# A change to a kernel

A Trainium2 kernel in Tile. Each change is traced through the code before it is run; then its result is given, and at the end why.

## The inputs

From the reference program:

~~~python
D_MODEL = 2048
BATCH = 1
SEQ = 1024
DEPTH = 1
DEC_BATCH = 8
DEC_SEQ = 16
PAST_LEN = 1024
CHUNK = 64
Q_BLOCK = 128
D_MIX = D_MODEL
D_POOL = D_MIX // 2
POOL_WINDOWS = (2, 4, 8, 16)
N_POOL_GROUPS = len(POOL_WINDOWS)
POOL_GROUP = D_POOL // N_POOL_GROUPS
POOL_HIST = max(POOL_WINDOWS) - 1
N_HEADS = 8
D_NOPE = 128
D_ROPE = 64
D_V = 128
D_MLA = N_HEADS * D_V
Q_RANK = D_MODEL // 4
KV_RANK = D_MODEL // 8
D_PLE = 256
ROPE_THETA = 10000.0
EPS = 1e-6
ATTN_SCALE = (D_NOPE + D_ROPE) ** -0.5
NEG_INF = -1e30
D_IN = 2 * D_POOL + Q_RANK + KV_RANK + D_ROPE + D_MLA
SPLIT_IDX = (D_POOL, 2 * D_POOL, 2 * D_POOL + Q_RANK, 2 * D_POOL + Q_RANK + KV_RANK,
             2 * D_POOL + Q_RANK + KV_RANK + D_ROPE)
kernel_name = 'hymba_pool_mla_streaming_step'
_drawn_inputs = setup_inputs
def setup_inputs(seed: int = 0) -> dict:
    key = jax.random.key(seed)
    ks = jax.random.split(key, 32)
    f32 = jnp.float32
    def nrm(k, shape, scale=1.0):
        return jax.random.normal(k, shape, f32) * scale
    def gain(k, n):
        return 1.0 + 0.1 * jax.random.normal(k, (DEPTH, n), f32)
    return {
        'x_prompt': nrm(ks[0], (BATCH, SEQ, D_MODEL)),
        'x_sample': nrm(ks[1], (DEC_BATCH, DEC_SEQ, D_MODEL)),
        'cache_ckv': nrm(ks[2], (DEPTH, DEC_BATCH, PAST_LEN, KV_RANK)),
        'cache_krope': nrm(ks[3], (DEPTH, DEC_BATCH, PAST_LEN, D_ROPE)),
        'state_pool': nrm(ks[4], (DEPTH, DEC_BATCH, POOL_HIST, D_POOL)),
        'p_prompt': nrm(ks[5], (DEPTH, BATCH, SEQ, D_PLE)),
        'p_sample': nrm(ks[6], (DEPTH, DEC_BATCH, DEC_SEQ, D_PLE)),
        'norm_g': gain(ks[7], D_MODEL),
        'w_in': nrm(ks[8], (DEPTH, D_MODEL, D_IN), D_MODEL ** -0.5),
        'q_norm_g': gain(ks[9], Q_RANK),
        'w_uq': nrm(ks[10], (DEPTH, Q_RANK, N_HEADS * (D_NOPE + D_ROPE)), Q_RANK ** -0.5),
        'kv_norm_g': gain(ks[11], KV_RANK),
        'w_ukv': nrm(ks[12], (DEPTH, KV_RANK, N_HEADS * (D_NOPE + D_V)), KV_RANK ** -0.5),
        'q_nope_g': gain(ks[13], D_NOPE),
        'q_rope_g': gain(ks[14], D_ROPE),
        'k_nope_g': gain(ks[15], D_NOPE),
        'k_rope_g': gain(ks[16], D_ROPE),
        'w_pool': nrm(ks[17], (DEPTH, N_POOL_GROUPS, POOL_GROUP, POOL_GROUP), POOL_GROUP ** -0.5),
        'pool_scale': gain(ks[18], D_POOL),
        'w_out': nrm(ks[19], (DEPTH, D_MIX, D_MODEL), D_MIX ** -0.5),
        'ple_norm_g': gain(ks[20], D_MODEL),
        'w_ple_gate': nrm(ks[21], (DEPTH, D_MODEL, D_MODEL), D_MODEL ** -0.5),
        'b_ple_gate': nrm(ks[22], (DEPTH, D_MODEL), 0.01),
        'w_ple': nrm(ks[23], (DEPTH, D_PLE, D_MODEL), D_PLE ** -0.5),
    }
def setup_inputs(seed=0):
    import zlib
    import numpy as np
    out = dict(_drawn_inputs(seed))
    spreads = {}
    factors = {'cache_ckv': 3.057,
     'cache_krope': 5.722,
     'q_norm_g': 8.0,
     'q_nope_g': 8.0,
     'q_rope_g': 8.0,
     'k_nope_g': 8.0,
     'ple_norm_g': 3.262,
     'b_ple_gate': 53.412}
    for name, (base, spread) in spreads.items():
        noise = np.random.default_rng([zlib.crc32(name.encode()), seed]).standard_normal(out[name].shape)
        drawn = base * np.exp(spread * noise) if base else spread * noise
        out[name] = __import__('jax').numpy.asarray(drawn.astype(out[name].dtype))
    for name, factor in factors.items():
        out[name] = (out[name] * factor).astype(out[name].dtype)
    return out
~~~

## The kernel

This version passes the check below. Parts that the changes do not touch are left out, as marked.

~~~python
from contextlib import ExitStack
import concourse.bass as bass
from concourse import mybir
F32 = mybir.dt.float32
F32R = mybir.dt.float32r
I32 = mybir.dt.int32
AF = mybir.ActivationFunctionType
ALU = mybir.AluOpType
AX = mybir.AxisListType
PSUM = bass.MemoryType.PSUM
DRAM = bass.MemoryType.DRAM
D = 2048
SEQ = 1024
NB = 8
NS = 16
NTOK = SEQ + NB * NS
P = 128
# ... lines 18 to 23 stand in the diff
DR = 64
QR = 512
KVR = 256
EPS = 1e-6
SCALE = (DN + DR) ** -0.5
NEG = -1e30
RSQRT_SEED = 1597463007.0
WKC = 4
GAINS = (("norm_g", KT), ("ple_norm_g", KT), ("q_norm_g", 4), ("kv_norm_g", 2), ("b_ple_gate", KT), ("pool_scale", 8),
         ("q_nope_g", 1), ("k_nope_g", 1))
class K:
    def __init__(self, tc, io):
        self.tc, self.nc, self.io = tc, tc.nc, io
        self.n = 0
        self.queue = []
    def later(self, gen):
        if next(gen, self) is not self:
            self.queue.append(gen)
    def tick(self):
        self.queue = [g for g in self.queue if next(g, self) is not self]
    def name(self, s):
        self.n += 1
        return f"{s}_{self.n}"
    def t(self, pool, shape, tag, dt=F32, **kw):
        return pool.tile(shape, dt, tag=tag, name=self.name(tag), **kw)
    def split(self, hi, lo, src, scale=None, eng=None):
        nc = self.nc
        eng = eng or nc.vector
        if scale is None:
            nc.scalar.activation(hi, src, AF.Copy)
            eng.tensor_tensor(lo, src, hi, ALU.subtract)
        else:
            nc.scalar.activation(hi, src, AF.Copy, scale=scale)
            eng.scalar_tensor_tensor(lo, src, scale, hi, ALU.mult, ALU.subtract)
    def mm3(self, out, sh, sl, mh, ml, start, stop):
        mm = self.nc.tensor.matmul
        mm(out, sh, mh, start=start, stop=False)
        mm(out, sl, mh, start=False, stop=False)
        self.last = mm(out, sh, ml, start=False, stop=stop)
    def rsqrt(self, pool, y, v, tag):
        ve = self.nc.vector
        shape = list(y.shape)
        a = self.t(pool, shape, tag + "a")
        ve.tensor_scalar(y.bitcast(I32), v.bitcast(I32), -0.5, RSQRT_SEED, ALU.mult, ALU.add)
        for _ in range(3):
            ve.tensor_tensor(a[:], y, y, ALU.mult)
            ve.scalar_tensor_tensor(a[:], a[:], -0.5, v, ALU.mult, ALU.mult)
            ve.scalar_tensor_tensor(y, a[:], 1.5, y, ALU.add, ALU.mult)
    def spread(self, pool, ps, out, r):
        nc = self.nc
        n = r.shape[1]
        rb = self.t(pool, [P, n, P], "sq")
        nc.vector.tensor_copy(rb[:], r[:].unsqueeze(2).to_broadcast([P, n, P]))
        for j in range(n):
            nc.tensor.transpose(ps[:, j * P:(j + 1) * P], rb[:, j, :], self.ident[:])
        nc.scalar.activation(out[:], ps[:, :n * P], AF.Copy)
def load_w(k, wp, src, chunks=range(KT // WKC), scales=None, bufs=5):
    nc = k.nc
    out = {}
    for c in chunks:
        raw = k.t(wp, [P, WKC, P], "wraw", bufs=3)
        nc.sync.dma_start(raw[:], src[:, c * WKC:(c + 1) * WKC, :])
        hi = k.t(wp, [P, WKC, P], "wh", F32R, bufs=bufs)
        lo = k.t(wp, [P, WKC, P], "wl", F32R, bufs=bufs)
        if scales is None:
            k.split(hi[:], lo[:], raw[:])
        else:
            for j in range(WKC):
                kt = c * WKC + j
                k.split(hi[:, j, :], lo[:, j, :], raw[:, j, :], scales[:, kt:kt + 1])
        out[c] = (hi, lo)
    return out
def project(k, ps, w, xh, xl, kts=range(KT)):
    for i, kt in enumerate(kts):
        hi, lo = w[kt // WKC]
        j = kt % WKC
        k.mm3(ps, hi[:, j, :], lo[:, j, :], xh[:, i, :], xl[:, i, :], i == 0, i == len(kts) - 1)
def phase1(k, sc):
    tc, nc, io = k.tc, k.nc, k.io
    es, left = ExitStack(), ExitStack()
    ap = [left.enter_context(tc.tile_pool(name="p1a", bufs=1, reuse_waits="tile")),
          es.enter_context(tc.tile_pool(name="p1b", bufs=1, side="right", reuse_waits="tile"))]
    wp = es.enter_context(tc.tile_pool(name="p1w", bufs=1, side="right", reuse_waits="tile"))
    rp = es.enter_context(tc.tile_pool(name="p1r", bufs=1, side="right", reuse_waits="tile"))
    mp = es.enter_context(tc.tile_pool(name="p1m", bufs=1, space=PSUM, reuse_waits="tile"))
    xh, xl = zip(*[[k.t(ap[t > 0], [P, KT, TB], f"A{t}{x}", F32R) for x in "hl"] for t in range(NT)])
    R = [k.t(rp, [P, TB], f"R{t}") for t in range(NT)]
# ... lines 111 to 116 left out
    def weights(kind, ct):
        if kind != "kr":
            return load_w(k, wp, io["w_in"][ct])
        out = []
        for c in range(KT // WKC):
            raw = k.t(wp, [P, WKC, DR], "wraw", bufs=3)
            nc.sync.dma_start(raw[:], io["w_kr"][:, c * WKC:(c + 1) * WKC, :])
            hl = k.t(wp, [P, WKC, P], "wh", F32R, bufs=5)
            k.split(hl[:, :, :DR], hl[:, :, DR:], raw[:])
            out.append(hl)
        return out
    k.ones = k.t(k.cp, [P, P], "ones")
# ... lines 129 to 131 left out
    with tc.tile_pool(name="p1x", bufs=1, side="right", reuse_waits="tile") as xp:
# ... lines 133 to 144 left out
    def row_factor(xp, t, j):
        part, v, r = stats[t]
# ... lines 147 to 177 left out
    def gated(pool, kind, n, t, w):
        ps = mm_bank()
        project(k, ps[:, :TB], w, xh[t], xl[t])
        k.tick()
        ev = k.t(pool, [P, TB], "ev", bufs=3)
# ... lines 183 to 185 left out
    with tc.tile_pool(name="p1c", bufs=1, side="right", reuse_waits="tile") as lp:
# ... lines 187 to 189 left out
        acc = {}
        for i, (kind, ct) in enumerate(cts[:7]):
            w, wn = (w0 if i == 0 else wn), weights(*cts[i + 1])
            for t in range(NT):
# ... lines 194 to 206 left out
                first = ct in (20, 16)
                last = ct in (21, 19)
                n = ct - (20 if kind == "ckv" else 16)
                ev = k.t(lp, [P, TB], "ev", bufs=3)
# ... lines 211 to 215 left out
                else:
                    sq = k.t(lp, [P, TB], "sq")
# ... lines 218 to 221 left out
        for i in range(2):
            w, wn = wn, weights(*cts[8 + i])
            for t in range(NT):
                gated(lp, "gp", i, t, w)
    with tc.tile_pool(name="p1p", bufs=1, side="right", reuse_waits="tile") as pp:
# ... lines 227 to 229 left out
        late = None
        for i, (kind, ct) in enumerate(cts[9:]):
            w, wn = wn, weights(*(cts[10 + i] if 10 + i < len(cts) else ("gm", 22)))
            for t in range(NT):
# ... lines 234 to 238 left out
                if late:
                    pool.mix(*late)
                    late = None
# ... lines 242 to 244 left out
                late = (ct // 2, t) if ct % 2 else None
        w, wn = wn, weights("gm", 23)
# ... lines 247 to 250 left out
    gp = es.enter_context(tc.tile_pool(name="p1g", bufs=1, side="right", reuse_waits="tile"))
    for i in range(1, 8):
        w, wn = wn, weights("gm", 23 + i) if i < 7 else None
# ... lines 254 to 261 left out
    nc, io = k.nc, k.io
# ... lines 263 to 275 left out
def rope_key(k, lp, aux_bank, ps, R, kc, ks, t, sc):
# ... lines 277 to 284 left out
    hl = k.t(lp, [P, 3, P], "krhl")
# ... lines 286 to 297 left out
    sl = slice(3 * t, 3 * t + 3)
# ... lines 299 to 309 left out
class Pool:
    def __init__(self, k, pp, aux_bank, inv, sc):
        self.k, self.pp, self.aux, self.inv, self.sc = k, pp, aux_bank, inv, sc
        self.d = {}
        self.prev = None
    def weights(self, g):
        k, pp = self.k, self.pp
        raw = k.t(pp, [P, 2, 256], "pwraw")
        k.nc.sync.dma_start(raw[:], k.io["w_pool"][g])
        self.wh = k.t(pp, [P, 2, 256], "pwh", F32R)
        self.wl = k.t(pp, [P, 2, 256], "pwl", F32R)
        k.split(self.wh[:], self.wl[:], raw[:])
    def window(self, u, n, out, w, lead=()):
        k, pp, nc = self.k, self.pp, self.k.nc
        L = n + HIST
        shape = [P] + list(lead) + [L]
# ... lines 326 to 337 left out
    def tile(self, ct, t, ps, R):
        k, pp, nc, io, sc = self.k, self.pp, self.k.nc, self.k.io, self.sc
        g, c2 = divmod(ct, 2)
        w = 2 << g
        d = k.t(pp, [P, TB], f"d{c2}", bufs=3 if c2 == 0 else 1)
        self.d[c2, t] = d
        n = TB if t < NT - 1 else SEQ - TB * (NT - 1)
        u = k.t(pp, [P, HIST + n], "u", bufs=2)
        if t == 0:
            nc.gpsimd.memset(u[:, :HIST], 0.0)
        else:
            nc.gpsimd.tensor_copy(u[:, :HIST], self.prev[:, TB:TB + HIST])
        self.prev = u
        nc.vector.tensor_tensor(u[:, HIST:], ps[:, :n], R[:, :n], ALU.mult)
        s = self.window(u[:], n, d[:, :n], w)
        if t == 0:
            m = w - 1
            x = k.t(pp, [P, 16], "head")
            nc.vector.tensor_tensor(x[:, :m], s[:, HIST:HIST + m], self.inv[:, :m], ALU.mult)
            nc.vector.tensor_tensor(d[:, :m], x[:, :m], u[:, HIST:HIST + m], ALU.subtract)
        if t == NT - 1:
            nc.sync.dma_start(io["npool"][ct][:, 0, :], u[:, n:n + HIST])
            us = k.t(pp, [P, NB, HIST + NS], "us")
            nc.sync.dma_start(us[:, :, :HIST], io["state_pool"][ct])
            nc.vector.tensor_tensor(us[:, :, HIST:], ps[:, n:TB].rearrange("p (b s) -> p b s", b=NB),
                                    R[:, n:].rearrange("p (b s) -> p b s", b=NB), ALU.mult)
            self.window(us[:], NS, d[:, n:].rearrange("p (b s) -> p b s", b=NB), w, (NB,))
            nc.sync.dma_start(io["npool"][ct][:, 1:, :], us[:, :, NS:])
    def mix(self, g, t):
        k, pp, nc, sc = self.k, self.pp, self.k.nc, self.sc
        hl = []
# ... lines 369 to 373 left out
        for o in range(2):
            n = 2 * g + o
            gate = k.t(pp, [P, TB], "ev", bufs=3)
            nc.sync.dma_start(gate[:], sc["gp"][t][:, n, :])
            ps = self.aux()
            sl = slice(o * P, (o + 1) * P)
# ... lines 380 to 384 left out
    nc, io, cp = k.nc, k.io, k.cp
# ... lines 386 to 392 left out
    k.ident = k.t(cp, [P, P], "ident")
class Embed:
    def __init__(self, k, es, sc, banks, bufs=2):
        self.k, self.sc, self.banks, self.bufs = k, sc, banks, bufs
        self.at = None
        self.pl = es.enter_context(k.tc.tile_pool(name="p5a", bufs=1, side="right", reuse_waits="tile"))
        self.pp = es.enter_context(k.tc.tile_pool(name="p5p", bufs=1, space=PSUM, reuse_waits="tile"))
    def block(self, t, cts=range(KT), bank=None):
        k, nc, io, pl = self.k, self.k.nc, self.k.io, self.pl
        if t != self.at:
            self.at = t
            self.ph = k.t(pl, [P, 2, TB], "h", F32R)
            self.pl_ = k.t(pl, [P, 2, TB], "l", F32R)
            for c in range(2):
                raw = k.t(pl, [P, TB], "raw")
                nc.scalar.dma_start(raw[:], io["pT"][t][:, c, :])
                k.split(self.ph[:, c, :], self.pl_[:, c, :], raw[:])
        for ct in cts:
            raw = k.t(pl, [P, 2, P], "wraw", bufs=4)
            nc.scalar.dma_start(raw[:], io["w_ple"][ct])
            wh = k.t(pl, [P, 2, P], "wh", F32R, bufs=self.bufs)
            wl = k.t(pl, [P, 2, P], "wl", F32R, bufs=self.bufs)
            k.split(wh[:], wl[:], raw[:])
            ps = bank() if bank and ct % 3 else k.t(self.pp, [P, 512], "p", bufs=self.banks)
            for c in range(2):
                k.mm3(ps[:, :TB], wh[:, c, :], wl[:, c, :], self.ph[:, c, :], self.pl_[:, c, :], c == 0, c == 1)
            ev = k.t(pl, [P, TB], "ev", bufs=2)
            nc.vector.tensor_copy(ev[:], ps[:, :TB])
            nc.scalar.dma_start(self.sc["ple"][t][:, ct, :], ev[:])
class Shared:
    def __init__(self, k):
        self.left = ExitStack()
        pl = self.left.enter_context(k.tc.tile_pool(name="mid", bufs=1, reuse_waits="tile"))
        self.wkh = k.t(pl, [P, 2, H * DN], "wkh", F32R)
        self.wkl = k.t(pl, [P, 2, H * DN], "wkl", F32R)
    def late(self, k, es):
        pr = es.enter_context(k.tc.tile_pool(name="midr", bufs=1, side="right", reuse_waits="tile"))
# ... lines 430 to 436 left out
def phase2(k, sc, sh, fill):
    tc, nc, io = k.tc, k.nc, k.io
    NQ = H * NS
    es = ExitStack()
    pl = es.enter_context(tc.tile_pool(name="p2a", bufs=1, reuse_waits="tile"))
    def bank(tag):
        return k.t(pp, [P, 512], tag, bufs=5 if tag == "pb" else 2)
    def raw_w(shape, src):
        raw = k.t(pl, shape, "raw", bufs=2)
        nc.sync.dma_start(raw[:], src)
        return raw
    def latent(nm, j, n, g, sfx="", bufs=2):
        t, cols = blk(j)
        pool = pl if nm == "ckv" and not sfx else pq
        raw = k.t(pool, [P, n, P], "raw" + nm + sfx, bufs=bufs if nm == "ckv" else 1)
# ... lines 452 to 456 left out
        hi = k.t(pool, [P, n, P], nm + "h" + sfx, F32R, bufs=bufs)
        lo = k.t(pool, [P, n, P], nm + "l" + sfx, F32R, bufs=bufs)
# ... lines 459 to 464 left out
    def load_kv(c):
        sl = slice((c % 2) * 512, (c % 2 + 1) * 512)
# ... lines 467 to 475 left out
    def inv_norms(*xs):
        v = k.t(pw, [P, len(xs), H], f"v{len(xs)}", bufs=2)
        r = k.t(pw, [P, len(xs), H], f"r{len(xs)}", bufs=2)
        for i, x in enumerate(xs):
            dim = x.shape[2]
            sq = k.t(pw, [P, H, dim], "sq")
# ... lines 482 to 494 left out
    def keys(j):
        ch, cl, _ = ckv[j]
        kn = k.t(pw, [P, H, DN], "kn")
        vv = k.t(pw, [P, H, DN], "vv")
        for c in range(4):
            ps = bank("pb")
            w = (wk, wv)[c // 2]
            sl = slice((c % 2) * 512, (c % 2 + 1) * 512)
# ... lines 503 to 505 left out
            src = ps[:].rearrange("p (h d) -> p h d", h=4)
# ... lines 507 to 522 left out
    def queries(j):
        ch, cl, _ = cq[j]
# ... lines 525 to 557 left out
    def hl(tag, shape, src):
        hi, lo = k.t(pw, shape, tag + "h", F32R), k.t(pw, shape, tag + "l", F32R)
        k.split(hi[:], lo[:], src)
        return hi, lo
    def latent_queries(g, q):
        w = hl("sw", [P, 4, KVR], raw_w([P, 4, KVR], io["w_kT"][:, 4 * g:4 * g + 4, :])[:])
        for rt in range(2):
            ps = k.t(pp, [P, 4, P], "pb", bufs=5)
            rs = slice(rt * P, (rt + 1) * P)
# ... lines 567 to 571 left out
    def own_keys(c8):
# ... lines 573 to 585 left out
        for c in range(2):
            ps = bank("pb")
            sl = slice(c * 512, (c + 1) * 512)
            for rt in range(2):
                k.mm3(ps[:], ch[:, rt, :], cl[:, rt, :], wk[0][:, rt, sl], wk[1][:, rt, sl], rt == 0, rt == 1)
            sq = k.t(pw, [P, 4, DN], "sq")
# ... lines 592 to 613 left out
        raw = k.t(pl, [P, H, P], "raw", bufs=2)
# ... lines 615 to 619 left out
    pp = es.enter_context(tc.tile_pool(name="p2p", bufs=1, space=PSUM, reuse_waits="tile"))
    pq = es.enter_context(tc.tile_pool(name="p2c", bufs=1, reuse_waits="tile"))
    pw = es.enter_context(tc.tile_pool(name="p2b", bufs=1, reuse_waits="tile"))
    cq = {8: latent("cq", 8, 4, k.q_norm_g)}
    wq = [(k.t(pq, [P, 4, TB], f"wqh{g}", F32R), k.t(pq, [P, 4, TB], f"wql{g}", F32R)) for g in range(4)]
    for g in range(4):
        for i in range(2):
            sl = slice(2 * i, 2 * i + 2)
# ... lines 628 to 636 left out
    def query_steps(j):
        _, qn, qr = queries(j)
# ... lines 639 to 648 left out
    def run(gen):
        k.tick()
        k.later(gen)
# ... lines 652 to 673 left out
def out_units(k, pl, pp, wp, sc):
    nc, io = k.nc, k.io
    mix = [(k.t(pl, [P, 8, TB], f"M{t}h", F32R), k.t(pl, [P, 8, TB], f"M{t}l", F32R)) for t in range(NT)]
    def fill(t, cs):
        for c in cs:
            raw = k.t(pl, [P, TB], "mraw", bufs=6)
            nc.sync.dma_start(raw[:], sc["mixp"][t][:, c, :])
            k.split(mix[t][0][:, c, :], mix[t][1][:, c, :], raw[:], eng=(nc.gpsimd, nc.vector)[c % 2])
    state = {"last": False}
    def units():
        w = load_w(k, wp, io["w_out"][0], range(2), bufs=4)
        for ct in range(KT):
            wn = load_w(k, wp, io["w_out"][ct + 1], range(2), bufs=4) if ct + 1 < KT else None
# ... lines 687 to 696 left out
def attend_prompt(k, sc):
    tc, nc, io = k.tc, k.nc, k.io
    es, left = ExitStack(), ExitStack()
    pl = left.enter_context(tc.tile_pool(name="p3a", bufs=1, reuse_waits="tile"))
# ... lines 701 to 703 left out
    def rope_keys():
        for t in range(NT):
# ... lines 706 to 708 left out
            sl = slice(t * TB, t * TB + n)
            k.split(krh[:, sl], krl[:, sl], raw[:, :n], eng=nc.gpsimd)
    def load(h, f):
        cols = slice(f * HW, (f + 1) * HW)
        eng = nc.gpsimd
        def pair(tag, src, shape):
            raw = k.t(pl, shape, "raw", bufs=4)
            nc.sync.dma_start(raw[:], src)
            hi = k.t(pl, shape, tag + "h", F32R, bufs=3)
            lo = k.t(pl, shape, tag + "l", F32R, bufs=3)
            k.split(hi[:], lo[:], raw[:], eng=eng)
            return hi, lo
        q = pair("q", sc["qT"][h][:, cols], [P, HW])
        kk = pair("k", sc["kT"][h][:, cols], [P, HW])
        raw = k.t(pl, [P, HW], "raw", bufs=4)
        for i in range(2):
            nc.sync.dma_start(raw[i * DR:(i + 1) * DR, :], sc["qrT"][h][:, cols])
        st = k.t(pl, [P, HW], "stk", F32R, bufs=3)
        nc.scalar.activation(st[:], raw[:], AF.Copy)
        eng.tensor_tensor(st[DR:, :], raw[DR:, :], st[DR:, :], ALU.subtract)
        v = pair("v", sc["v"][h][:, f * 4:(f + 1) * 4, :], [P, 4, DN])
        return q, kk, st, v
    class Head:
        def __init__(self, h, first):
            self.h = h
            self.parts = [first]
            self.pts = {}
            self.gate = k.t(wl, [P, SEQ], "gate")
            self.out = k.t(wl, [P, SEQ], "out")
            for t in range(NT):
                n = min(TB, SEQ - t * TB)
                nc.sync.dma_start(self.gate[:, t * TB:t * TB + n], sc["gm"][t][:, h, :n])
# ... lines 741 to 761 left out
        def turn(self, j, e):
            qq = slice((j % 2) * P, (j % 2 + 1) * P)
            for c in range(0, j + 1, 4):
                n = min(4, j + 1 - c)
                if (j // 2, c) not in self.pts:
                    self.pts[j // 2, c] = [k.t(wl, [P, 4, 256], f"pt{x}", F32R, bufs=3) for x in "hl"]
                pth, ptl = self.pts[j // 2, c]
                tp = k.t(pp, [P, 4, P], "t", bufs=2)
                for x in range(n):
                    nc.tensor.transpose(tp[:, x, :], e[:, (c + x) * P:(c + x + 1) * P], k.ident[:])
                nc.scalar.activation(pth[:, :n, qq], tp[:, :n, :], AF.Copy)
                nc.vector.tensor_tensor(ptl[:, :n, qq], tp[:, :n, :], pth[:, :n, qq], ALU.subtract)
        def values(self, i):
            o = k.t(pp, [P, 256], "o", bufs=1)
            last = 2 * i + 1
            for kt in range(last + 1):
                vh, vl = self.parts[kt // 4][3]
                pth, ptl = self.pts[i, kt // 4 * 4]
                qq = slice(P if kt == last else 0, 256)
                x = kt % 4
                k.mm3(o[:, qq], vh[:, x, :], vl[:, x, :], pth[:, x, qq], ptl[:, x, qq], kt == 0, kt == last)
            w = slice(i * 256, (i + 1) * 256)
            nc.vector.tensor_tensor(self.out[:, w], o[:], self.gate[:, w], ALU.mult)
            if i == 3:
                for t in range(NT):
                    n = min(TB, SEQ - t * TB)
                    nc.sync.dma_start(sc["mixm"][t][:, self.h, :n], self.out[:, t * TB:t * TB + n])
    part = load(0, 0)
    rope_keys()
    yield
    wp = es.enter_context(tc.tile_pool(name="w", bufs=1, side="right", reuse_waits="tile"))
    fs = ExitStack()
    fp = fs.enter_context(tc.tile_pool(name="p3f", bufs=1, side="right", reuse_waits="tile"))
    pp = fs.enter_context(tc.tile_pool(name="p3p", bufs=1, space=PSUM, reuse_waits="tile"))
    wl = left.enter_context(tc.tile_pool(name="p3b", bufs=1, reuse_waits="tile"))
    fill, units, state = out_units(k, fp, pp, wp, sc)
    late = None
    for h in range(H):
        hd = Head(h, part)
        for j in range(8):
            e = hd.scores(j)
            if h == 0 and j < 6:
                fill(j // 2, range(j % 2 * 4, j % 2 * 4 + 4))
            if late:
                late[0].values(late[1])
                late = None
            if j == 0:
                hd.parts.append(load(h, 1))
            if j == 4 and h + 1 < H:
                part = load(h + 1, 0)
            if j > (2 if h == 0 else 4 if h == H - 1 else 1):
                next(units, None)
            hd.turn(j, e)
            if j % 2:
# ... lines 816 to 827 stand in the diff
    t, o = divmod(j, TB // P)
    return t, slice(o * P, (o + 1) * P)
def attend_samples(k, sc, sh, between, fill):
    tc, nc, io = k.tc, k.nc, k.io
    es = ExitStack()
    bp = es.enter_context(tc.tile_pool(name="p4w", bufs=1, side="right", reuse_waits="tile"))
    kp = tc.tile_pool(name="p4k", bufs=1, reuse_waits="tile")
    kb = kp.__enter__()
    pp = es.enter_context(tc.tile_pool(name="p4p", bufs=1, space=PSUM, reuse_waits="tile"))
    NQ = H * NS
    NK = 9
    HK = 4
    KW = 448
    wkh, wkl, qp, qr, lnew, cnw = sh.wkh, sh.wkl, sh.qp, sh.qr, sh.lnew, sh.cnw
    def heads(a):
        return a.rearrange("p (h s) -> p h s", s=NS)
    def queries(b):
        m = m3[b % 2]
        k.split(m[0][:, :, P:], m[1][:, :, P:], qp[:, :, b, :])
        qhl = k.t(kb, [P, 2 * NQ], "qhl", F32R, bufs=2)
        k.split(qhl[:, :NQ], qhl[:, NQ:], qr[:, b, :])
        return m, qhl
    def keys(b, f):
        cols = slice(f * HK * P, (f + 1) * HK * P)
        raw = k.t(kb, [P, 2, HK * P], "raw", bufs=2)
# ... lines 853 to 855 left out
        k.split(ch[:], cl[:], raw[:], eng=nc.gpsimd if b + f else nc.vector)
        kraw = k.t(kb, [P, HK * P], "kraw", bufs=2)
        for i in range(2):
            nc.sync.dma_start(kraw[i * DR:(i + 1) * DR, :], io["cache_krT"][b][:, cols])
        ks = k.t(kb, [P, HK * P], "ks", F32R, bufs=2)
        nc.scalar.activation(ks[:], kraw[:], AF.Copy)
        nc.vector.tensor_tensor(ks[DR:, :], kraw[DR:, :], ks[DR:, :], ALU.subtract)
        return ch, cl, ks
    def scores(b, f, l, q, ch, cl, ks):
# ... lines 865 to 867 left out
        for j in range(HK):
            c = slice(j * P, (j + 1) * P)
# ... lines 870 to 879 left out
            sq = k.t(kb, [P, H * DN], "sq", bufs=2)
# ... lines 881 to 891 left out
        eng = nc.vector if b == NB - 1 and f else nc.gpsimd
        eng.tensor_tensor(lv, lv, ls[:, :, NQ:2 * NQ], ALU.add)
        eng.tensor_tensor(lv, lv, ls[:, :, 2 * NQ:], ALU.add)
    def weigh(b, l):
# ... lines 896 to 923 left out
        rs = k.t(bp, [P, 1], "rsum")
# ... lines 925 to 928 left out
        for rt in range(2):
            nc.tensor.transpose(a[:, rt, :], on[:, rt * P:(rt + 1) * P], k.ident[:])
        for rt in range(2):
            nc.vector.tensor_copy(pv[:, rt, :, b, :], heads(a[:, rt, :]))
    first = keys(0, 0)
    pv = k.t(bp, [P, 2, H, NB, NS], "pv")
    m3 = [[k.t(kb, [P, 2, P + NQ], f"m3{x}{i}", F32R) for x in "hl"] for i in range(2)]
# ... lines 936 to 938 left out
    cn = [[k.t(bp, [P, HK, KVR + 2], f"cn{x}{i}", F32R) for x in "hl"] for i in range(3)]
    for pair in cn:
        for tl, v in zip(pair, (1.0, 0.0)):
            nc.scalar.activation(tl[:, :, KVR:], k.ones[:, :2 * HK].rearrange("p (a b) -> p a b", b=2), AF.Copy, scale=v)
    pend = None
    for b in range(NB):
        q = queries(b)
        l = k.t(bp, [P, NK, NQ], "l", bufs=2)
        for f in range(2):
            scores(b, f, l, q, *(keys(b, f) if b + f else first))
# ... lines 949 to 954 left out
    yield
    weigh(*pend)
    with tc.issue_after(sh.last.ins):
        fill(lambda: k.t(pp, [P, 3, 512], "k", bufs=2)[:, 0, :])
    gate = k.t(bp, [P, H, P], "gate")
    nc.sync.dma_start(gate[:], sc["gm"][NT - 1][:, :, TB - P:])
    for g in range(4):
        raw = k.t(bp, [P, 2, 2 * DN], "raw", bufs=2)
        nc.sync.dma_start(raw[:], io["w_kv"][:, :, 1024 + g * 256:1280 + g * 256])
        wvh = k.t(bp, [P, 2, 2 * DN], "wvh", F32R, bufs=3)
        wvl = k.t(bp, [P, 2, 2 * DN], "wvl", F32R, bufs=3)
        k.split(wvh[:], wvl[:], raw[:])
        ps = k.t(pp, [P, 3, 512], "k", bufs=2)[:, 0, :2 * P].rearrange("p (a q) -> p a q", a=2)
        for i in range(2):
            h = 2 * g + i
            hs = slice(i * DN, (i + 1) * DN)
            ph = k.t(bp, [P, 2, NB * NS], "ph", F32R, bufs=2)
            pl_ = k.t(bp, [P, 2, NB * NS], "pl", F32R, bufs=2)
            k.split(ph[:], pl_[:], pv[:, :, h, :, :].rearrange("p r b s -> p r (b s)"))
            for rt in range(2):
                k.mm3(ps[:, i, :], wvh[:, rt, hs], wvl[:, rt, hs], ph[:, rt, :], pl_[:, rt, :], rt == 0, rt == 1)
        gs = gate[:, 2 * g:2 * g + 2, :]
        nc.vector.tensor_tensor(gs, ps, gs, ALU.mult)
# ... lines 978 to 1065 stand in the diff
    sc = {}
    for n, w in (("ckv", 2), ("cq", 4), ("gp", 8), ("gm", 8), ("mixp", 8), ("mixm", 8), ("hp", KT), ("ple", KT)):
        a = sc[n + "_all"] = k.t(dp, [P, w, NTOK], n)
# ... lines 1069 to 1075 stand in the diff
    sc["qrT"] = k.t(dp, [H, DR, NTOK], "qrT")
    return sc
def layer(tc, io):
    k = K(tc, io)
    with tc.tile_pool(name="dram", bufs=1, space=DRAM) as dp, tc.tile_pool(name="const", bufs=1) as cp:
        sc = scratch(dp, k)
        k.cp = cp
        first = phase1(k, sc)
        next(first)
        shared = Shared(k)
        with ExitStack() as es:
            proj = phase2(k, sc, shared, lambda: embed.block(0, range(16)))
            next(proj)
            next(first)
            shared.late(k, es)
            embed = Embed(k, es, sc, 1)
            next(proj)
            embed.block(1, range(8))
            next(proj)
            def between(b):
                if b == 0:
                    embed.block(1, range(8, 16))
            samples = attend_samples(k, sc, shared, between, lambda bank: embed.block(2, bank=bank))
            next(samples)
            shared.left.close()
# ... lines 1101 to 1112 stand in the diff
    x = np.concatenate([i["x_prompt"].reshape(SEQ, D), i["x_sample"].reshape(NB * NS, D)])
    o["xT"] = c(x.reshape(NT, TB, KT, P).transpose(0, 3, 2, 1))
    o["xN"] = c(x.reshape(9, P, D))
    p = np.concatenate([i["p_prompt"].reshape(SEQ, 256), i["p_sample"].reshape(NB * NS, 256)])
    o["pT"] = c(p.reshape(NT, TB, 2, P).transpose(0, 3, 2, 1))
    w = i["w_in"][0]
    kr = 2048 + QR + KVR
    wn = np.concatenate([w[:, :kr], w[:, kr + DR:]], axis=1)
    def tiles(a):
        r, n = a.shape
        return c(a.reshape(r // P, P, n // P, P).transpose(2, 1, 0, 3))
    def cols(a):
        return c(a.reshape(-1, P).T)
    o["w_in"] = tiles(wn)
    o["w_kr"] = c(w[:, kr:kr + DR].reshape(KT, P, DR).transpose(1, 0, 2))
    o["w_out"], o["w_ple_gate"], o["w_ple"] = (tiles(i[n][0]) for n in ("w_out", "w_ple_gate", "w_ple"))
    o["w_uq"] = c(i["w_uq"][0].reshape(4, P, 4, TB).transpose(2, 1, 0, 3))
    kv = i["w_ukv"][0].reshape(KVR, H, 2, DN)
    o["w_kv"] = c(kv.reshape(2, P, H, 2, DN).transpose(1, 0, 3, 2, 4).reshape(P, 2, 2 * H * DN))
    o["w_kT"] = c(kv[:, :, 0, :].transpose(2, 1, 0))
    o["w_pool"] = c(i["w_pool"][0].reshape(4, 2, P, 256).transpose(0, 2, 1, 3))
    o["gains"] = np.concatenate([cols(i[n]) for n, _ in GAINS], axis=1)
    for n in ("q_rope_g", "k_rope_g"):
        g = i[n][0]
        o[n + "2"] = c(np.stack([g, np.concatenate([g[DR // 2:], g[:DR // 2]])]))
    o["state_pool"] = c(i["state_pool"][0].reshape(NB, HIST, 8, P).transpose(2, 3, 0, 1))
    ck = i["cache_ckv"][0]
    o["cache_n"] = c(ck.reshape(NB, 8, P, KVR).transpose(0, 2, 1, 3))
    o["cache_T"] = c(ck.reshape(NB, 1024, 2, P).transpose(0, 3, 2, 1))
    o["cache_krT"] = c(i["cache_krope"][0].transpose(0, 2, 1))
    o["ident"] = np.eye(P, dtype=np.float32)
    pos = np.concatenate([np.arange(SEQ), np.tile(np.arange(1024, 1024 + NS), NB)]).astype(np.float32)
    inv = (10000.0 ** (-np.arange(0, DR, 2) / DR)).astype(np.float32)
    ang = (pos[:, None] * inv[None, :]).astype(np.float64)
    cs, sn = np.cos(ang).astype(np.float32), np.sin(ang).astype(np.float32)
    o["rope_cos"] = c(np.concatenate([cs, cs], axis=1).reshape(9, P, DR).transpose(1, 0, 2))
    o["rope_sin"] = c(np.concatenate([-sn, sn], axis=1).reshape(9, P, DR).transpose(1, 0, 2))
    o["inv_cnt"] = np.tile(np.float32(1) / np.arange(1, 17, dtype=np.float32), (P, 1))
# ... lines 1151 to 1160 stand in the diff
    return (c(y[:SEQ].reshape(1, SEQ, D)), c(y[SEQ:].reshape(NB, NS, D)),
            c(ckv[:SEQ].reshape(1, 1, SEQ, KVR)), c(kr[:SEQ].reshape(1, 1, SEQ, DR)), c(pool[:1].reshape(1, 1, HIST, 8 * P)),
            c(ckv[SEQ:].reshape(1, NB, NS, KVR)), c(kr[SEQ:].reshape(1, NB, NS, DR)),
            c(pool[1:].reshape(1, NB, HIST, 8 * P)))
def kernel(**inputs):
    import numpy as np
    import concourse.bacc as bacc
    import concourse.tile as tile
    from concourse.bass_utils import run_bass_kernel_spmd
    arrays = layouts(np, {n: np.asarray(a) for n, a in inputs.items()})
    nc = bacc.Bacc("TRN2", target_bir_lowering=False, num_devices=1)
    io = {n: nc.dram_tensor(n, a.shape, F32, kind="ExternalInput").ap() for n, a in arrays.items()}
    for n, s in _OUTS.items():
        io[n] = nc.dram_tensor(n, s, F32, kind="ExternalOutput").ap()
    with tile.TileContext(nc, schedule_with_timeline_sim=True) as tc:
# ... lines 1176 to 1178 left out
~~~

## The check

Each version is built for the chip and then run in the instruction-level simulator with its race detector on. The run must end, and the outputs must be finite and agree with the reference within bounds. A version can fail by a data race, a semaphore race, a deadlock, NaN or inf, wrong values, a read of memory that it has not written, or a refusal by the build. The simulator fills memory that was never written with NaN and refuses most reads of bytes that still belong to an earlier tile. Tile gives a tile its slot at its first write; tiles of one tag take their slots in the order in which the code first writes them, while other ready work may be reordered; a deadlock over slots is found when the kernel is built.

## Change 1, to the kernel above

~~~diff
--- before.py
+++ after.py
@@ -18,6 +18,9 @@
 KT = D // P
 TB = 384
 NT = NTOK // TB
+NF = 448
+NR = NTOK - 2 * NF
+REST = slice(2 * NF, NTOK)
 HIST = 15
 H = 8
 DN = 128
@@ -816,12 +819,11 @@
                 late = hd, j // 2
     late[0].values(late[1])
     left.close()
-    yield wp
+    yield
     state["last"] = True
     for _ in units:
         pass
     fs.close()
-    yield
     es.close()
     yield
 def blk(j):
@@ -978,88 +980,234 @@
         nc.sync.dma_start(sc["mixm"][NT - 1][:, 2 * g:2 * g + 2, TB - P:], gs)
     es.close()
     yield
-def phase5(k, sc, wp):
+class Quick:
+    OPS = ("11", "S2", "12", "S1", "S3", "22", "S4")
+    def __init__(self, k, op, tp, wp, ep, bank):
+        self.k, self.op, self.tp, self.wp, self.ep, self.bank = k, op, tp, wp, ep, bank
+        self.turn = 0
+    def lo_engine(self):
+        self.turn += 1
+        return (self.k.nc.gpsimd, self.k.nc.vector, self.k.nc.vector)[self.turn % 3]
+    def operands(self, load):
+        k, nc = self.k, self.k.nc
+        A = {}
+        def put(n, j, src):
+            hl = [k.t(self.op, [P, NF], f"{n}_{j}{x}", F32R) for x in "hl"]
+            k.split(hl[0][:], hl[1][:], src, eng=self.lo_engine())
+            A[n, j] = hl
+        for j in range(4):
+            a11, a12, a21, a22 = [k.t(self.tp, [P, NF], f"a{i}") for i in range(4)]
+            load(a11, 0, j)
+            load(a21, 1, j)
+            load(a22, 1, j + 4)
+            load(a12, 0, j + 4)
+            put("11", j, a11[:])
+            s = k.t(self.tp, [P, NF], "as")
+            nc.gpsimd.tensor_tensor(s[:], a21[:], a22[:], ALU.add)
+            put("S1", j, s[:])
+            put("22", j, a22[:])
+            nc.gpsimd.tensor_tensor(a21[:], a11[:], a21[:], ALU.subtract)
+            put("S3", j, a21[:])
+            nc.gpsimd.tensor_tensor(s[:], s[:], a11[:], ALU.subtract)
+            put("S2", j, s[:])
+            put("12", j, a12[:])
+            nc.gpsimd.tensor_tensor(a12[:], a12[:], s[:], ALU.subtract)
+            put("S4", j, a12[:])
+        return A
+    def raw(self, src, i):
+        raw = self.k.t(self.wp, [P, WKC, P], "wraw", bufs=6)
+        self.k.nc.sync.dma_start(raw[:], src[:, i * WKC:(i + 1) * WKC, :])
+        return raw
+    def hl(self, src, eng=None):
+        out = [self.k.t(self.wp, [P, WKC, P], f"w{x}", F32R, bufs=7) for x in "hl"]
+        self.k.split(out[0][:], out[1][:], src[:], eng=eng)
+        return out
+    def sums(self, src, m, c):
+        k, nc = self.k, self.k.nc
+        b11, b12 = self.raw(src[2 * m], 2 * c), self.raw(src[2 * m + 1], 2 * c)
+        W = {1: self.hl(b11)}
+        b22, b21 = self.raw(src[2 * m + 1], 2 * c + 1), self.raw(src[2 * m], 2 * c + 1)
+        t1, t2, t4 = [k.t(self.wp, [P, WKC, P], "wt", bufs=3) for _ in range(3)]
+        nc.gpsimd.tensor_tensor(t1[:], b12[:], b11[:], ALU.subtract)
+        nc.gpsimd.tensor_tensor(t2[:], b22[:], t1[:], ALU.subtract)
+        W[6] = self.hl(t2)
+        W[2] = self.hl(b21)
+        W[5] = self.hl(t1)
+        nc.gpsimd.tensor_tensor(b12[:], b22[:], b12[:], ALU.subtract)
+        W[7] = self.hl(b12)
+        nc.gpsimd.tensor_tensor(t4[:], b21[:], t2[:], ALU.subtract)
+        W[4] = self.hl(t4)
+        W[3] = self.hl(b22)
+        return W
+    def product(self, ps, A, n, w, start):
+        for j in range(4):
+            first, last = j == 0, j == 3
+            ah, al = A[n, j]
+            mm = self.k.nc.tensor.matmul
+            sh, sl = w[0][:, j, :], w[1][:, j, :]
+            mm(ps, sh, ah[:], start=start and first, stop=False, skip_group_check=not start)
+            mm(ps, sl, ah[:], start=False, stop=False, skip_group_check=not start)
+            mm(ps, sh, al[:], start=False, stop=last, skip_group_check=not start)
+    def run(self, src, c, A, prior, done):
+        k, nc, ep = self.k, self.k.nc, self.ep
+        n = len(src) // 2
+        W = self.sums(src, 0, c)
+        late = None
+        def plus(s, q):
+            if q is None:
+                return s
+            nc.gpsimd.tensor_tensor(q[:], q[:], s[:], ALU.add)
+            return q
+        for m in range(n + 1):
+            if m < n:
+                Wn = self.sums(src, m + 1, c) if m + 1 < n else None
+                c0, c1 = 2 * m, 2 * m + 1
+                a, b, d = [self.bank()[:, :NF] for _ in range(3)]
+                self.product(a, A, "11", W[1], True)
+                s1 = k.t(ep, [P, NF], "s1", bufs=2)
+                nc.scalar.activation(s1[:], a, AF.Copy)
+            if late:
+                late[0]()
+            if m < n:
+                self.product(b, A, "S2", W[6], True)
+                u2 = k.t(ep, [P, NF], "u2", bufs=2)
+                nc.vector.tensor_tensor(u2[:], b, s1[:], ALU.add)
+            if late:
+                late[1]()
+            if m < n:
+                self.product(a, A, "12", W[2], False)
+                done(c0, 0, a, prior(c0, 0))
+                self.product(d, A, "S1", W[5], True)
+                self.product(b, A, "S3", W[7], False)
+                u3 = k.t(ep, [P, NF], "u3")
+                nc.vector.tensor_tensor(u3[:], b, s1[:], ALU.add)
+                done(c1, 1, d, plus(u3, prior(c1, 1)))
+                def rest0(b=b, w=W[4], s1=s1, c0=c0):
+                    self.product(b, A, "22", w, False)
+                    done(c0, 1, b, plus(s1, prior(c0, 1)))
+                def rest1(d=d, w=W[3], u2=u2, c1=c1):
+                    self.product(d, A, "S4", w, False)
+                    done(c1, 0, d, plus(u2, prior(c1, 0)))
+                late = rest0, rest1
+                W = Wn
+    def plain(self, src, c, X, done):
+        k = self.k
+        def weights(ct):
+            return [self.hl(self.raw(src[ct], 2 * c + i), (k.nc.vector, k.nc.gpsimd)[i * (ct % 2)]) for i in range(2)]
+        w = weights(0)
+        for ct in range(len(src)):
+            wn = weights(ct + 1) if ct + 1 < len(src) else None
+            ps = self.bank()[:, :NR]
+            for j in range(8):
+                hi, lo = w[j // 4]
+                k.mm3(ps, hi[:, j % 4, :], lo[:, j % 4, :], X[0][:, j, :], X[1][:, j, :], j == 0, j == 7)
+            done(ct, ps)
+            w = wn
+def phase5(k, sc):
     tc, nc, io = k.tc, k.nc, k.io
     es = ExitStack()
-    ep = es.enter_context(tc.tile_pool(name="p6e", bufs=1, reuse_waits="tile"))
-    ms = ExitStack()
-    mp = ms.enter_context(tc.tile_pool(name="p6m", bufs=1, reuse_waits="tile"))
+    xp = es.enter_context(tc.tile_pool(name="p6x", bufs=1, reuse_waits="tile"))
+    def remainder(src, scales=None):
+        X = [k.t(xp, [P, 8, NR], f"X{x}", F32R) for x in "hl"]
+        for j in range(8):
+            raw = k.t(xp, [P, NR], "xraw", bufs=3)
+            nc.sync.dma_start(raw[:], src[:, j, REST])
+            k.split(X[0][:, j, :], X[1][:, j, :], raw[:], None if scales is None else scales[:, j:j + 1])
+        return X
+    X = remainder(sc["mixm_all"])
+    yield
+    pp = es.enter_context(tc.tile_pool(name="p6p", bufs=1, space=PSUM, reuse_waits="tile"))
+    wp = es.enter_context(tc.tile_pool(name="p6w", bufs=1, side="right", reuse_waits="tile"))
+    op = es.enter_context(tc.tile_pool(name="p6o", bufs=1, reuse_waits="tile"))
+    tp = es.enter_context(tc.tile_pool(name="p6t", bufs=1, reuse_waits="tile"))
+    ep = es.enter_context(tc.tile_pool(name="p6e", bufs=1, side="right", reuse_waits="tile"))
+    blocks = slice(0, NF), slice(NF, 2 * NF), REST
     def bank():
         return k.t(pp, [P, 512], "mm", bufs=7)
-    def ev():
-        return k.t(ep, [P, TB], "ev", bufs=5)
-    def block(pool, t, tag, n):
-        return k.t(pool, [P, n, TB], f"{tag}{t}h", F32R), k.t(pool, [P, n, TB], f"{tag}{t}l", F32R)
-    def fill(b, c, src):
-        raw = ev()
-        nc.sync.dma_start(raw[:], src)
-        k.split(b[0][:, c, :], b[1][:, c, :], raw[:])
-    mix = [block(mp, t, "M", KT // 2) for t in range(NT)]
-    for t in range(NT):
-        for c in range(KT // 2):
-            fill(mix[t], c, sc["mixm"][t][:, c, :])
-    yield
-    pp = es.enter_context(tc.tile_pool(name="p6p", bufs=1, space=PSUM, reuse_waits="tile"))
-    ap = es.enter_context(tc.tile_pool(name="p6a", bufs=1, side="right", reuse_waits="tile"))
-    res = [block(ap, t, "A", KT) for t in range(NT - 1)]
-    acc = [k.t(ep, [P, TB], f"R{t}") for t in range(NT)]
-    half = range(KT // 2, KT)
-    def w_out(ct):
-        return load_w(k, wp, io["w_out"][ct], (2, 3), bufs=4)
-    def w_gate(ct):
-        return load_w(k, wp, io["w_ple_gate"][ct], scales=k.ple_norm_g, bufs=4)
-    w = w_out(0)
-    for ct in range(KT):
-        wn = w_out(ct + 1) if ct + 1 < KT else None
-        for t in range(NT):
-            ps = bank()
-            project(k, ps[:, :TB], w, *mix[t], half)
-            h = ev()
-            nc.sync.dma_start(h[:], sc["hp"][t][:, ct, :])
-            nc.vector.tensor_tensor(h[:], ps[:, :TB], h[:], ALU.add)
-            if t < NT - 1:
-                k.split(res[t][0][:, ct, :], res[t][1][:, ct, :], h[:])
-            else:
-                nc.sync.dma_start(sc["h"][:, ct, :], h[:])
-            if ct == 0:
-                nc.scalar.activation(acc[t][:], h[:], AF.Square)
-            else:
-                sq = k.t(ep, [P, TB], "sq")
-                nc.scalar.activation(sq[:], h[:], AF.Square)
-                nc.gpsimd.tensor_tensor(acc[t][:], acc[t][:], sq[:], ALU.add)
-        w = wn
-    ms.close()
-    w = w_gate(0)
-    lp = es.enter_context(tc.tile_pool(name="p6l", bufs=1, reuse_waits="tile"))
-    res.append(block(lp, NT - 1, "A", KT))
-    for c in range(KT):
-        fill(res[-1], c, sc["h"][:, c, :])
-    R = acc
-    for t in range(NT):
+    qk = Quick(k, op, tp, wp, ep, bank)
+    acc = [k.t(ep, [P, NF if t < 2 else NR], f"R{t}") for t in range(3)]
+    def tile(tag, t, bufs=3):
+        return k.t(ep, [P, NF], tag, bufs=bufs)[:, :NF if t < 2 else NR]
+    def load(tag, src, ct, t, bufs=3):
+        q = tile(tag, t, bufs)
+        nc.sync.dma_start(q, src[:, ct, blocks[t]])
+        return q
+    begun = set()
+    def residual(ct, t, ps, q):
+        h = tile("o", t)
+        nc.vector.tensor_tensor(h, ps, q, ALU.add)
+        nc.sync.dma_start(sc["h"][:, ct, blocks[t]], h)
+        if t not in begun:
+            begun.add(t)
+            nc.scalar.activation(acc[t][:], h, AF.Square)
+        else:
+            sq = tile("sq", t, 1)
+            nc.scalar.activation(sq, h, AF.Square)
+            nc.gpsimd.tensor_tensor(acc[t][:], acc[t][:], sq, ALU.add)
+    def before(ct, t):
+        return load("q", sc["hp_all"], ct, t)
+    def rows(src):
+        def fill(a, t, c):
+            nc.sync.dma_start(a[:], src[:, c, blocks[t]])
+        return fill
+    def factors(t):
+        n = 112 if t < 2 else P
+        w = acc[t].shape[1] // n
         a = k.t(pp, [P, 512], "aux")
-        for j in range(3):
-            nc.tensor.matmul(a[:, j:j + 1], acc[t][:, j * P:(j + 1) * P], k.ones[:, :1], start=True, stop=True)
-        v = k.t(ep, [P, 3], "v", bufs=2)
-        r = k.t(ep, [P, 3], "r", bufs=2)
-        nc.vector.tensor_scalar(v[:], a[:, :3], 1.0 / D, EPS, ALU.mult, ALU.add)
-        k.rsqrt(ep, r[:], v[:], "rs")
-        k.spread(ep, k.t(pp, [P, 512], "aux"), R[t], r)
-    for ct in range(KT):
-        wn = w_gate(ct + 1) if ct + 1 < KT else None
-        for t in range(NT):
-            hi, lo = res[t]
-            ps = bank()
-            project(k, ps[:, :TB], w, hi, lo)
-            e, g = ev(), ev()
-            nc.sync.dma_start(e[:], sc["ple"][t][:, ct, :])
-            h = ev()
-            nc.gpsimd.tensor_tensor(h[:], hi[:, ct, :], lo[:, ct, :], ALU.add)
-            nc.vector.tensor_tensor(g[:], ps[:, :TB], R[t][:], ALU.mult)
-            nc.scalar.activation(g[:], g[:], AF.Sigmoid, bias=k.b_ple_gate[:, ct:ct + 1])
-            nc.vector.tensor_tensor(g[:], g[:], e[:], ALU.mult)
-            nc.vector.tensor_tensor(g[:], g[:], h[:], ALU.add)
-            nc.sync.dma_start(io["yT"][ct][:, t, :], g[:])
-        w = wn
+        for j in range(w):
+            nc.tensor.matmul(a[:n, j:j + 1], acc[t][:, j * n:(j + 1) * n], k.ones[:, :1], start=True, stop=True)
+        v = k.t(ep, [P, 4], "v", bufs=2)[:n, :w]
+        r = k.t(ep, [P, 4], "r", bufs=2)[:n, :w]
+        nc.vector.tensor_scalar(v, a[:n, :w], 1.0 / D, EPS, ALU.mult, ALU.add)
+        k.rsqrt(ep, r, v, "rs")
+        rb = k.t(tp, [P, 4, P], "rb")[:n, :w, :]
+        nc.vector.tensor_copy(rb, r.unsqueeze(2).to_broadcast([n, w, P]))
+        ps = k.t(pp, [P, 512], "aux")
+        for j in range(w):
+            nc.tensor.transpose(ps[:, j * n:(j + 1) * n], rb[:, j, :], k.ident[:n, :n])
+        nc.scalar.activation(acc[t][:], ps[:, :w * n], AF.Copy)
+    A = qk.operands(rows(sc["mixm_all"]))
+    w_out = [io["w_out"][ct][:, 8:, :] for ct in range(KT)]
+    qk.plain(w_out, 0, X, lambda ct, ps: residual(ct, 2, ps, before(ct, 2)))
+    X = remainder(sc["h"], k.ple_norm_g)
+    qk.run(w_out, 0, A, before, residual)
+    def normed(first):
+        def fill(a, t, c):
+            c += first
+            nc.sync.dma_start(a[:], sc["h"][:, c, blocks[t]])
+            nc.vector.scalar_tensor_tensor(a[:], a[:], k.ple_norm_g[:, c:c + 1], acc[t][:], ALU.mult, ALU.mult)
+        return fill
+    def keep(ct, t, ps, q):
+        o = tile("o", t)
+        if q is None:
+            nc.scalar.activation(o, ps, AF.Copy)
+        else:
+            nc.vector.tensor_tensor(o, ps, q, ALU.add)
+        nc.sync.dma_start(sc["part"][:, ct, blocks[t]], o)
+    def gate(ct, t, ps, q):
+        e, h = load("e", sc["ple_all"], ct, t, 2), load("h", sc["h"], ct, t, 2)
+        o = tile("o", t)
+        nc.vector.tensor_tensor(o, ps, q, ALU.add)
+        if t == 2:
+            nc.vector.tensor_tensor(o, o, acc[2][:], ALU.mult)
+        nc.scalar.activation(o, o, AF.Sigmoid, bias=k.b_ple_gate[:, ct:ct + 1])
+        nc.vector.tensor_tensor(o, o, e, ALU.mult)
+        nc.gpsimd.tensor_tensor(o, o, h, ALU.add)
+        nc.sync.dma_start(io["yT"][ct][:, blocks[t]], o)
+    def partial(ct, t):
+        return load("q", sc["part"], ct, t)
+    w_gate = [io["w_ple_gate"][ct] for ct in range(KT)]
+    for t in range(3):
+        factors(t)
+    for c in range(2):
+        A = qk.operands(normed(8 * c))
+        if c == 0:
+            qk.plain(w_gate, c, X, lambda ct, ps: keep(ct, 2, ps, None))
+            X = remainder(sc["h"][:, 8:, :], k.ple_norm_g[:, 8:])
+            qk.run(w_gate, c, A, lambda ct, t: None, keep)
+        else:
+            qk.plain(w_gate, c, X, lambda ct, ps: gate(ct, 2, ps, partial(ct, 2)))
+            qk.run(w_gate, c, A, partial, gate)
     es.close()
     yield
 def scratch(dp, k):
@@ -1069,7 +1217,8 @@
         sc[n] = [a[:, :, t * TB:(t + 1) * TB] for t in range(NT)]
     for n in ("s_ckv", "s_cq", "krT2"):
         sc[n] = [k.t(dp, [P, TB], f"{n}{t}") for t in range(NT)]
-    sc["h"] = k.t(dp, [P, KT, TB], "h2")
+    sc["h"] = k.t(dp, [P, KT, NTOK], "h2")
+    sc["part"] = k.t(dp, [P, KT, NTOK], "part")
     sc["kT"] = k.t(dp, [H, DN, SEQ], "kT")
     sc["v"] = k.t(dp, [H, P, 8, DN], "v")
     sc["qT"] = k.t(dp, [H, DN, SEQ], "qT")
@@ -1101,12 +1250,11 @@
             prompt = attend_prompt(k, sc)
             next(prompt)
             next(samples)
-        wp = next(prompt)
-        last = phase5(k, sc, wp)
+        next(prompt)
+        last = phase5(k, sc)
         next(last)
         next(prompt)
         next(last)
-        next(prompt)
 def layouts(np, i):
     c = np.ascontiguousarray
     o = {}
@@ -1151,10 +1299,10 @@
     b = np.arange(P) // NS
     o["own"] = np.where(b[:, None] == np.arange(NB)[None, :], 0.0, NEG).astype(np.float32)
     return o
-_OUTS = {"yT": (KT, P, NT, TB), "ckvT": (NT, P, 2, TB), "krope": (P, 9, DR), "npool": (8, P, 9, HIST)}
+_OUTS = {"yT": (KT, P, NTOK), "ckvT": (NT, P, 2, TB), "krope": (P, 9, DR), "npool": (8, P, 9, HIST)}
 def results(np, r):
     c = np.ascontiguousarray
-    y = r["yT"].transpose(2, 3, 0, 1).reshape(NTOK, D)
+    y = r["yT"].transpose(2, 0, 1).reshape(NTOK, D)
     ckv = r["ckvT"].transpose(0, 3, 2, 1).reshape(NTOK, KVR)
     kr = r["krope"].transpose(1, 0, 2).reshape(NTOK, DR)
     pool = r["npool"].transpose(2, 3, 0, 1).reshape(9, HIST, 8 * P)
~~~

### Trace

1. The diff in order.
 - Constants: NF=448, NR=1152-896=256, REST=896:1152.
 - `attend_prompt`: yields no pool; `fs` and `es` now close together.
 - `Quick`: seven-product block multiply, with tags `11_0h`..., `a0`-`a3`, `as`, `wraw` (6), `wh`/`wl` (7), `wt` (3), `s1`, `u2`, `u3`, and PSUM tag `mm`.
 - `phase5`: pools p6x, p6o, p6t on the left, p6w and p6e on the right, p6p in PSUM; new row factors, residual, partial and gate.
 - `scratch`: `h` grows to NTOK columns, `part` is new.
 - `layer`: one `next(prompt)` fewer.
 - `yT`: becomes (KT,P,NTOK), with a new transpose in `results`.

2. Pool order. `next(prompt)` runs `left.close()` and yields. `phase5` then opens p6x on the left and loads X. The next `next(prompt)` drains `units`, closes `fs` (p3f, p3p) and then `es` (w); the right side opened w before p3f, so closing is last-in first-out. Only then does `next(last)` open p6p. Embed's PSUM pool sits on the layer's ExitStack, which ends before the `next(prompt)` written at outer indentation. Banks: `mm` 7 + `aux` 1 = 8. This fits.

3. Who writes the DRAM sources? `mixm` is written by `values` and the sample phase, both emitted before p6x loads. The views `sc[n] = [a[:, :, ...]...]` are slices of the same `_all` tile, so Tile sees the overlap. `hp` is completed by the `for _ in units` drain, as before. `ple_all` comes from Embed blocks 0 to 2. `h` is stored by `residual` before `normed` or the second `remainder` reads it: the second X reads columns REST, all stored by `plain` for ct 0 to 15. `part` is stored by `keep` for t=2 in `plain` and for t=0,1 in `run`, before `partial` loads it. Nothing is unwritten.

4. Is the algebra right? With t1=B12-B11, t2=B22-t1, t3=B22-B12, and S1=A21+A22, S2=S1-A11, S3=A11-A21, S4=A12-S2:
 - bank a: A11·B11, copied to s1, then +A12·B21 = C11, `done(c0, 0)`.
 - bank b: S2·t2; u2=b+s1. Then +S3·t3; u3=b+s1. Then +A22·(B21-t2), plus s1 = C21, `done(c0, 1)`.
 - bank d: S1·t1, plus u3 = C22, `done(c1, 1)`. Then +S4·B22, plus u2 = C12, `done(c1, 0)`.
 These are Winograd's identities; the sign of t4 is absorbed by `b21 - t2`. In `operands`, each in-place subtract follows the split that reads the old value. B11 and B12 are `src[2m]` and `src[2m+1]` at chunk 2c; B21 and B22 are at chunk 2c+1. A halves j and j+4 match.

5. Accumulation. The first product has `start=True` at j=0 only; its twelve matmuls set the bits over 448 columns. The second product in that bank has start False and adds. The Trainium skill (PSUM) says VectorE and ScalarE accesses leave the bits alone, and that a synchronised read in mid-group is allowed. Each `mm` tile is its own bank (1792 of 2048 bytes), so no other `first_mm` clears it. Tile orders the read of `a` into s1 before the A12 product.

6. Slots in `run`. Does sums(m+1), written in the code before product m, block? `wh` writes go 1,6,2,5,7,4,3. Consumption goes 11(1), S2(6), 12(2), S1(5), S3(7), and then in trip m+1 `late[0]` (4) and `late[1]` (3): the same order. In trip 0, W'1 waits for product 11, which needs only W1. On ScalarE the s1 copy is later in code than the W' splits, but an unavailable slot does not hold back other ready work under the stated rule. First trip: seven free slots. Middle trip: W'4 waits for a slot that product 11 of trip m+1 or `late[0]` frees, and these need only W'1 and old W4. At m=8 only the two closures run, with arguments captured as defaults before `W = Wn`. No cycle.

7. Other rings. s1 has 2: s1(m) dies in `late[0]` of m+1, after s1(m+1) is written, so two are live. u2 has 2 for the same reason. u3 dies at once. Banks: b and d of m plus a, b, d of m+1 make at most 5 of 7. `wraw`: the four tiles of one `sums` fit in 6, and later loads wait only on earlier splits. `wt` holds exactly t1, t2, t4. `aux` has 1: `a` is released by the `tensor_scalar` before the transposes write.

8. Engines. GpSimd gets only SBUF operands: `plus` adds s1/u2/u3 to a loaded q, and the splits are SBUF. VectorE adds have one PSUM input, `ps`. `Copy` with a column scale follows `load_w`'s form.

9. `factors`: t<2 has n=112, w=4; t=2 has n=128, w=2. The matmul gives [n,1] at column j. `rb[:, j, :]` is [n,128], transposed by `ident[:n,:n]` into [128,n]; w·n=448 or 256 matches `acc[t]`. `v`, `r` and `rb` are fully written in the slice that is read. The row sum covers all ct: `begun` starts each t once, then adds.

10. Does the norm apply once? t<2: `normed` multiplies by gain and `acc[t]`. t=2: X carries gain only, and `gate` multiplies `ps + q` by `acc[2]`. Bias then enters the sigmoid. Both agree with the old form.

11. Operand form. For c=0, `prior` is None, so `keep` passes s1, u3 or u2 as tiles without `[:]`. The printed builder calls use `[:]`. Whether a bare tile is taken is not shown; this is a residual doubt, not a finding.

12. SBUF bytes per partition.
 - p6o: 7·4·2·1792 = 100352.
 - p6t: 5·1792+2048 = 11008.
 - p6x: 2·8192+3·1024 = 19456.
 - p6w: (6+14+3)·2048 = 47104.
 - p6e: 1792·2+1024 = 4608; s1,u2,u3 = 5 tiles and q,o,sq,e,h = 11, so 16·1792 = 28672; v, r, rsa at 32 bytes = 160; 33440 in all.
 Sum 211360. The Trainium skill (SBUF) gives about 208 KiB, leaving about 1,500 for the constants. Visible: ones 512, ident 512, gains 64·4 = 256, 1280 in all. The total, near 212640, fits by some 200 bytes. The remaining constant lines are left out, so the margin cannot be closed.

13. Outputs: `yT[ct][:, blocks[t]]` covers 0:448, 448:896 and 896:1152; `transpose(2, 0, 1)` gives token, ct, partition. Correct. Winograd sums with hi/lo splitting lose little accuracy.

14. Weighing: no certain fault. The riskiest new access is the second accumulation into banks a, b, d after a read; it is closed by `start=start and first` and `skip_group_check=not start` together with one bank per tile. The doubts that remain are both refusals: the narrow space total and the bare tile operand. The forecast is a pass.

Verdict before the run: it passes the check (chance of passing: 72 in 100).

### Result

The version passed the check.

## Why change 1 passed

A near version read memory that it had not written, or went out of bounds:

~~~text
RuntimeError: Attempt to read data for sbuf tensor R1_2989_17365 (id: 2323) accessed memory that's potentially conflicting with
  - M1h_2097_12927 (line 51, 
~~~

From that version to this one:

~~~diff
--- before.py
+++ after.py
@@ -1133,9 +1133,11 @@
         nc.sync.dma_start(q, src[:, ct, blocks[t]])
         return q
+    begun = set()
     def residual(ct, t, ps, q):
         h = tile("o", t)
         nc.vector.tensor_tensor(h, ps, q, ALU.add)
         nc.sync.dma_start(sc["h"][:, ct, blocks[t]], h)
-        if ct == 0:
+        if t not in begun:
+            begun.add(t)
             nc.scalar.activation(acc[t][:], h, AF.Square)
         else:
~~~

The row-square sums `acc` were the easiest place to break, because `run` does not finish column tiles in order. For m=0 the `done` calls come as (0,0), (1,1), (0,1), (1,0), the last two deferred into `rest0` and `rest1`. So token block 1 receives ct=1 before ct=0.

The near version opened the sum with `if ct == 0:`. At (1,1) it took the else branch, and `nc.gpsimd.tensor_tensor(acc[t][:], acc[t][:], sq, ALU.add)` read `acc[1]` before any write. The message names exactly that tile, `R1_2989_17365`, against bytes of the earlier `M1h_2097_12927`. It prints no instruction, but R1 alone fits, since blocks 0 and 2 do meet ct=0 first (`plain` counts up from 0). From the code, not run: the later ct=0 square would also have overwritten the ct=1 term.

`if t not in begun:` with `begun.add(t)` makes whichever call is written first for each t the Square that writes `acc[t]`. All later ones add, and Tile's dependency on the tile keeps that order. The deciding rule, a first access that writes, is the simulator's refusal shown in the message. The old kernel could use `ct == 0` because its ct loop was outermost and ascending.

On a chip. No chip run of this version is shown, and a pass in the simulator leaves that open.

The trace in hindsight. The forecast was right. Step 9 decided it with "`begun` starts each t once, then adds"; step 4 had listed the four `done` calls, but bank by bank and not in the order they run, so the trace never showed that block 1 begins at ct=1. Step 14 instead ranked the second accumulation into a bank as riskiest.

Two clauses above are false, without effect on the verdict. In step 4, `a21` is not split before its in-place subtract; its old value is read by the add into `s`. In step 7, later `wraw` loads wait not only on splits: the last readers of `b11` and `b21` are the subtracts that make `t1` and `t4`.

The pass settles the two open doubts: the space total of step 12 fits, and the bare tile operand of step 11 is accepted. Step 12 rested partly on left-out constant lines, step 11 on builder behaviour not shown, and the accuracy remark in step 13 on no count.

To carry over. When a loop is replaced by a schedule that defers some blocks, list the order in which each accumulator is really first touched, and check that its initialising branch is keyed to that first touch and not to an index value such as `ct == 0`.
